# Earlier start of the vector engine's keep term for even heads in the stick-breaking attention of layer 1

A Trainium2 kernel in raw Bass, reviewed for correctness before it was run.

## The reference

~~~python
import math
import jax, jax.numpy as jnp
from jax import lax
import numpy as np
D_MODEL = 1024
BATCH = 1
SEQ = 256
DEPTH = 2
HEAD_DIM = 64
A_HEADS = D_MODEL // (4 * HEAD_DIM)
B_HEADS = D_MODEL // (2 * HEAD_DIM)
C_HEADS = D_MODEL // HEAD_DIM
A_QK = A_HEADS * 2 * HEAD_DIM
A_VW = A_HEADS * 2 * HEAD_DIM
B_W = B_HEADS * HEAD_DIM
C_W = C_HEADS * HEAD_DIM
EVEN_SPLITS = (A_QK, 2 * A_QK, 2 * A_QK + A_VW, 2 * A_QK + A_VW + B_W,
               2 * A_QK + A_VW + 2 * B_W, 2 * A_QK + A_VW + 3 * B_W)
EVEN_IN = 2 * A_QK + A_VW + 3 * B_W + B_HEADS
EVEN_OUT = A_VW + B_W
N_GROUPS = 4
N_EXPERTS = 8
TOP_K = 2
D_EXPERT = D_MODEL // 2
ROPE_THETA = 10000.0
Q_BLOCK = 128
RMS_EPS = 1e-6
FORGET_BIAS = 3.0
MAX_POS_OFFSET = 1024
kernel_name = 'hybrid_diff_fox_stickbreak_hmoe'
def rms_norm(x, g):
    xf = x.astype(jnp.float32)
    y = xf * lax.rsqrt(jnp.mean(xf * xf, axis=-1, keepdims=True) + RMS_EPS)
    return (y * g.astype(jnp.float32)).astype(x.dtype)
def rope(x, positions):
    d = x.shape[-1]
    half = d // 2
    inv = ROPE_THETA ** (-2.0 * jnp.arange(half, dtype=jnp.float32) / d)
    ang = positions.astype(jnp.float32)[..., None] * inv
    cos = jnp.cos(ang)[:, :, None, :]
    sin = jnp.sin(ang)[:, :, None, :]
    xf = x.astype(jnp.float32)
    x1, x2 = xf[..., :half], xf[..., half:]
    return jnp.concatenate([x1 * cos - x2 * sin, x2 * cos + x1 * sin], axis=-1).astype(x.dtype)
def causal_mask(i0, i1, strict):
    t = jnp.arange(i0, i1)[:, None]
    s = jnp.arange(i1)[None, :]
    return (t > s) if strict else (t >= s)
def sweep_query_blocks(block_fn, seq):
    return jnp.concatenate([block_fn(i0, i0 + Q_BLOCK) for i0 in range(0, seq, Q_BLOCK)], axis=1)
def diff_fox_mixer(h, positions, w_in, b_f, qn_a, kn_a, lam, subln_g, qn_b, kn_b, w_out, layer_idx):
    bsz, seq, _ = h.shape
    scale = HEAD_DIM ** -0.5
    proj = h @ w_in
    qa, ka, va, qb, kb, vb, fb = jnp.split(proj, list(EVEN_SPLITS), axis=-1)
    qa = rope(rms_norm(qa.reshape(bsz, seq, 2 * A_HEADS, HEAD_DIM), qn_a), positions)
    ka = rope(rms_norm(ka.reshape(bsz, seq, 2 * A_HEADS, HEAD_DIM), kn_a), positions)
    qa = qa.reshape(bsz, seq, A_HEADS, 2, HEAD_DIM)
    ka = ka.reshape(bsz, seq, A_HEADS, 2, HEAD_DIM)
    va = va.reshape(bsz, seq, A_HEADS, 2 * HEAD_DIM)
    lambda_init = 0.8 - 0.6 * math.exp(-0.3 * layer_idx)
    lam32 = lam.astype(jnp.float32)
    lam_full = (jnp.exp(jnp.sum(lam32[0] * lam32[1])) - jnp.exp(jnp.sum(lam32[2] * lam32[3]))
                + lambda_init)
    def diff_block(i0, i1):
        s = jnp.einsum('bqhcd,bkhcd->bhcqk', qa[:, i0:i1], ka[:, :i1]).astype(jnp.float32) * scale
        p = jax.nn.softmax(jnp.where(causal_mask(i0, i1, False), s, -jnp.inf), axis=-1)
        w = (p[:, :, 0] - lam_full * p[:, :, 1]).astype(va.dtype)
        return jnp.einsum('bhqk,bkhe->bqhe', w, va[:, :i1])
    o_a = sweep_query_blocks(diff_block, seq)
    o_a = rms_norm(o_a, subln_g) * (1.0 - lambda_init)
    qb = rms_norm(qb.reshape(bsz, seq, B_HEADS, HEAD_DIM), qn_b)
    kb = rms_norm(kb.reshape(bsz, seq, B_HEADS, HEAD_DIM), kn_b)
    vb = vb.reshape(bsz, seq, B_HEADS, HEAD_DIM)
    log_f = jax.nn.log_sigmoid((fb + b_f).astype(jnp.float32))
    cum_f = jnp.transpose(jnp.cumsum(log_f, axis=1), (0, 2, 1))
    def fox_block(i0, i1):
        s = (jnp.einsum('bqhd,bkhd->bhqk', qb[:, i0:i1], kb[:, :i1]).astype(jnp.float32) * scale
             + (cum_f[:, :, i0:i1, None] - cum_f[:, :, None, :i1]))
        p = jax.nn.softmax(jnp.where(causal_mask(i0, i1, False), s, -jnp.inf), axis=-1)
        return jnp.einsum('bhqk,bkhd->bqhd', p.astype(vb.dtype), vb[:, :i1])
    o_b = sweep_query_blocks(fox_block, seq)
    o = jnp.concatenate([o_a.reshape(bsz, seq, A_VW), o_b.reshape(bsz, seq, B_W)], axis=-1)
    return o @ w_out
def stick_breaking_mixer(h, w_in, w_out):
    bsz, seq, _ = h.shape
    scale = HEAD_DIM ** -0.5
    q, k, v = jnp.split(h @ w_in, 3, axis=-1)
    q = q.reshape(bsz, seq, C_HEADS, HEAD_DIM)
    k = k.reshape(bsz, seq, C_HEADS, HEAD_DIM)
    v = v.reshape(bsz, seq, C_HEADS, HEAD_DIM)
    def sb_block(i0, i1):
        z = jnp.einsum('bqhd,bkhd->bhqk', q[:, i0:i1], k[:, :i1]).astype(jnp.float32) * scale
        mask = causal_mask(i0, i1, True)
        log_beta = jax.nn.log_sigmoid(z)
        log_keep = jnp.where(mask, jax.nn.log_sigmoid(-z), 0.0)
        later = lax.cumsum(log_keep, axis=3, reverse=True) - log_keep
        a = jnp.where(mask, jnp.exp(log_beta + later), 0.0).astype(v.dtype)
        return jnp.einsum('bhqk,bkhd->bqhd', a, v[:, :i1])
    o = sweep_query_blocks(sb_block, seq)
    return o.reshape(bsz, seq, C_W) @ w_out
def hier_moe(h, w_gr, b_gr, w_er, b_er, w1, w3, w2):
    bsz, seq, d = h.shape
    hf = h.reshape(bsz * seq, d)
    g_prob = jax.nn.softmax((hf @ w_gr + b_gr).astype(jnp.float32), axis=-1)
    g_w, g_idx = lax.top_k(g_prob, 1)
    g_onehot = jax.nn.one_hot(g_idx[:, 0], N_GROUPS, dtype=jnp.float32)
    e_all = (jnp.einsum('nd,gde->nge', hf, w_er) + b_er).astype(jnp.float32)
    e_logits = jnp.einsum('nge,ng->ne', e_all, g_onehot)
    e_w, e_idx = lax.top_k(jax.nn.softmax(e_logits, axis=-1), TOP_K)
    e_w = e_w / jnp.sum(e_w, axis=-1, keepdims=True)
    within = jnp.einsum('nk,nke->ne', e_w, jax.nn.one_hot(e_idx, N_EXPERTS, dtype=jnp.float32))
    gate = ((g_onehot * g_w)[:, :, None] * within[:, None, :]).astype(h.dtype)
    y = jnp.zeros_like(hf)
    for g in range(N_GROUPS):
        hid = (jax.nn.silu(jnp.einsum('nd,edf->nef', hf, w1[g]))
               * jnp.einsum('nd,edf->nef', hf, w3[g]))
        y = y + jnp.einsum('nef,efd->nd', hid * gate[:, g, :, None], w2[g])
    return y.reshape(bsz, seq, d)
def setup_inputs(seed: int = 0) -> dict:
    key = jax.random.key(seed)
    ks = jax.random.split(key, 32)
    f32 = jnp.float32
    def nrm(k, shape, s):
        return jax.random.normal(k, shape, f32) * s
    n_even = (DEPTH + 1) // 2
    n_odd = DEPTH // 2
    D = D_MODEL
    positions = (jnp.arange(SEQ, dtype=jnp.int32)[None, :]
                 + jax.random.randint(ks[2], (BATCH, 1), 0, MAX_POS_OFFSET, dtype=jnp.int32))
    return {
        'x': nrm(ks[0], (BATCH, SEQ, D), 1.0),
        'c': nrm(ks[1], (BATCH, D), 1.0),
        'positions': positions,
        'mod_w': nrm(ks[3], (DEPTH, D, 6 * D), 0.5 * D ** -0.5),
        'mod_b': nrm(ks[4], (DEPTH, 6 * D), 0.02),
        'norm1_g': 1.0 + nrm(ks[5], (DEPTH, D), 0.02),
        'norm2_g': 1.0 + nrm(ks[6], (DEPTH, D), 0.02),
        'ev_w_in': nrm(ks[7], (n_even, D, EVEN_IN), D ** -0.5),
        'ev_b_f': FORGET_BIAS + nrm(ks[8], (n_even, B_HEADS), 0.5),
        'ev_qn_a': 1.0 + nrm(ks[9], (n_even, HEAD_DIM), 0.02),
        'ev_kn_a': 1.0 + nrm(ks[10], (n_even, HEAD_DIM), 0.02),
        'ev_lam': nrm(ks[11], (n_even, 4, HEAD_DIM), 0.1),
        'ev_subln_g': 1.0 + nrm(ks[12], (n_even, 2 * HEAD_DIM), 0.02),
        'ev_qn_b': 1.0 + nrm(ks[13], (n_even, HEAD_DIM), 0.02),
        'ev_kn_b': 1.0 + nrm(ks[14], (n_even, HEAD_DIM), 0.02),
        'ev_w_out': nrm(ks[15], (n_even, EVEN_OUT, D), EVEN_OUT ** -0.5),
        'od_w_in': nrm(ks[16], (n_odd, D, 3 * C_W), D ** -0.5),
        'od_w_out': nrm(ks[17], (n_odd, C_W, D), C_W ** -0.5),
        'moe_w_gr': nrm(ks[18], (DEPTH, D, N_GROUPS), D ** -0.5),
        'moe_b_gr': nrm(ks[19], (DEPTH, N_GROUPS), 0.01),
        'moe_w_er': nrm(ks[20], (DEPTH, N_GROUPS, D, N_EXPERTS), D ** -0.5),
        'moe_b_er': nrm(ks[21], (DEPTH, N_GROUPS, N_EXPERTS), 0.01),
        'moe_w1': nrm(ks[22], (DEPTH, N_GROUPS, N_EXPERTS, D, D_EXPERT), D ** -0.5),
        'moe_w3': nrm(ks[23], (DEPTH, N_GROUPS, N_EXPERTS, D, D_EXPERT), D ** -0.5),
        'moe_w2': nrm(ks[24], (DEPTH, N_GROUPS, N_EXPERTS, D_EXPERT, D), D_EXPERT ** -0.5),
    }
def reference(x, c, positions, mod_w, mod_b, norm1_g, norm2_g, ev_w_in, ev_b_f, ev_qn_a, ev_kn_a,
              ev_lam, ev_subln_g, ev_qn_b, ev_kn_b, ev_w_out, od_w_in, od_w_out, moe_w_gr, moe_b_gr,
              moe_w_er, moe_b_er, moe_w1, moe_w3, moe_w2):
    c_act = jax.nn.silu(c)
    for l in range(DEPTH):
        mod = c_act @ mod_w[l] + mod_b[l]
        shift1, scale1, gate1, shift2, scale2, gate2 = [m[:, None, :] for m in jnp.split(mod, 6, axis=-1)]
        h = rms_norm(x, norm1_g[l]) * (1.0 + scale1) + shift1
        if l % 2 == 0:
            e = l // 2
            mix = diff_fox_mixer(h, positions, ev_w_in[e], ev_b_f[e], ev_qn_a[e], ev_kn_a[e], ev_lam[e],
                                 ev_subln_g[e], ev_qn_b[e], ev_kn_b[e], ev_w_out[e], l)
        else:
            o = l // 2
            mix = stick_breaking_mixer(h, od_w_in[o], od_w_out[o])
        x = x + gate1 * mix
        h = rms_norm(x, norm2_g[l]) * (1.0 + scale2) + shift2
        x = x + gate2 * hier_moe(h, moe_w_gr[l], moe_b_gr[l], moe_w_er[l], moe_b_er[l],
                                 moe_w1[l], moe_w3[l], moe_w2[l])
    return x
_drawn_inputs = setup_inputs
def setup_inputs(seed=0):
    import zlib
    import numpy as np
    out = dict(_drawn_inputs(seed))
    spreads = {}
    factors = {'norm1_g': 6.726,
     'norm2_g': 3.399,
     'ev_qn_a': 8.0,
     'ev_kn_a': 8.0,
     'ev_lam': 2.701,
     'ev_subln_g': 8.0,
     'ev_qn_b': 8.0,
     'ev_kn_b': 8.0,
     'moe_b_gr': 8.0,
     'moe_b_er': 6.251}
    for name, (base, spread) in spreads.items():
        noise = np.random.default_rng([zlib.crc32(name.encode()), seed]).standard_normal(out[name].shape)
        drawn = base * np.exp(spread * noise) if base else spread * noise
        out[name] = __import__('jax').numpy.asarray(drawn.astype(out[name].dtype))
    for name, factor in factors.items():
        out[name] = (out[name] * factor).astype(out[name].dtype)
    return out
~~~

## The kernel before

This version passed the check below.

Parts that the change does not touch are left out, as marked.

~~~python
import math
from contextlib import ExitStack
import numpy as np
import concourse.bass as bass
from concourse import mybir
ALU = mybir.AluOpType
ACT = mybir.ActivationFunctionType
F32 = mybir.dt.float32
I32 = mybir.dt.int32
AX_X = mybir.AxisListType.X
P = 128
D = 1024
T = 256
TT = T // P
KC = D // P
DEPTH = 2
HD = 64
NHH = 16
GROUPS = 4
EXPERTS = 8
NE = GROUPS * EXPERTS
LOGITS = GROUPS + NE
FE = D // 2
FC = FE // P
SEATS = 32
ROUNDS = T // SEATS
QUADS = NE // 4
COL = 512
RING = 6
IN_UNITS = 6
OUT_UNITS = D // COL
FIRST, GATE1, SECOND, GATE2, NEXT, HIGH = range(6)
MOD_ROWS = ((0, 1), (2,), (3, 4), (5,), (0, 1), (0, 1))
MOD_UNITS = (2, 2, 4, 2, 4, 2)
LOW_ITEMS = 4
GATE_THEN_OUT = [(GATE2, 0), (GATE2, 1), ("out", 0), ("out", 1)]
DENSE_ORDER = [[(FIRST, 0), (FIRST, 1), (HIGH, 0), (HIGH, 1), ("in", 0), ("in", 1), (GATE1, 0), (GATE1, 1)] +
# ... lines 38 to 40 left out
DENSE_UNITS = [len(order) for order in DENSE_ORDER]
MOD_AT = [[[order.index((g, e)) for e in range(MOD_UNITS[g]) if (g, e) in order] for g in range(6)]
          for order in DENSE_ORDER]
IN_AT = [[order.index(("in", u)) for u in range(IN_UNITS)] for order in DENSE_ORDER]
OUT_AT = [[order.index(("out", u)) for u in range(OUT_UNITS)] for order in DENSE_ORDER]
BY_DVE = [[kind in ((GATE1, SECOND) if l else (NEXT,)) for kind, _ in DENSE_ORDER[l]] for l in range(DEPTH)]
PE_UNITS = [DENSE_UNITS[l] - sum(BY_DVE[l]) for l in range(DEPTH)]
EARLY_ITEMS = TT * IN_UNITS // 2
LATE_PARTS = [{0: [(6, 1)], 1: [(7, 0), (7, 1)], 2: [(8, 0), (8, 1)], 3: [(9, 0), (9, 1)],
# ... lines 50 to 53 left out
EXPERT_SLOTS = RING + 2
LATE_SUMS_BANK = 5
PAIR_UNITS = 24
LEAD_CHUNKS = 2
LEAD = LEAD_CHUNKS * FE
GATHERS = 2 + 4
LAST_PAIR = QUADS // 2 - 1
ALONE = (6, 7)
SHARED = 5
LAST_UNITS = list(range(12)) + [u for u in range(12) if u not in ALONE]
LAG = (2, 3)
SECOND_AT = 8
GATE_LOADS_AT = 9
COL_LOADS_AT = 13
ROUTER_LOADS_AT = 15
ALONE_AT = (3, 1)
APART_AT = (4, 4)
SECOND_PART_AT = (12, 2)
SECOND_COLS_AT = (13, 4)
GATE2_AT = ((14, 15), (12, 13))
ADD_SUMS_AT = (17, 1)
NEXT_AHEAD = 4
NEXT_SUMS = {0: 5, 1: 1, 2: 1, 3: 1, 4: 1, 5: 1, 6: 1, 7: 1}
PARTS = ({FIRST: 1, GATE1: 3, SECOND: 4, GATE2: 7}, {FIRST: 5, SECOND: 8, GATE2: 10})
HT_STEPS = 6
O_SQUARE_AT = 11
COPY_FIRST_FROM = 10
O_READY_AT = 13
O_TURN_AT = 14
MIXED_AT = (9, 12, 16)
O_OUT_AT = (15, 14)
QUAD_UNITS = 12
EXPERT_UNITS = QUAD_UNITS * QUADS
LAYER_UNITS = PE_UNITS[0] + EXPERT_UNITS
ATT = P + T
SCALE = HD ** -0.5
EPS = 1e-6
FAR = -1e30
ROPE_THETA = 10000.0
TWO_PI_A = 6.28125
TWO_PI_B = 2.0 ** -10 + 2.0 ** -11 + 2.0 ** -12 + 2.0 ** -13 + 2.0 ** -14 + 2.0 ** -15 + 2.0 ** -16
TWO_PI_C = float(2 * math.pi - TWO_PI_A - TWO_PI_B)
ROUNDER = 1.5 * 2.0 ** 23
PI_BELOW = 3.1415925
EXP_AND_LN = "natural_log_exp_and_others"
FIRST_SLOTS = [0, 1, 2, 3, 4, 5, 0, 1, 2, 3, 4, 5, 0, 1, 2, 0, 1, 3, 4, 2, 5, 0, 1, 3]
FREED = [4, 2, 5, 0, 1, 3]
def occupant(u, slot):
    return max(v for v in range(u) if FIRST_SLOTS[v] == slot)
def plan_slots():
# ... lines 104 to 106 left out
    for l in range(DEPTH):
        units = []
        lead = min(l, 1)
        for u in range(DENSE_UNITS[l]):
            slot = FIRST_SLOTS[u] if l == 0 else RING if u < lead else order[(u - lead) % RING]
# ... lines 112 to 121 left out
DENSE_AT, EXPERT_AT = plan_slots()
SPARE = T
# ... lines 124 to 139 left out
PAIR_FILLS = 16 * PAIR_UNITS // EXPERT_SLOTS
# ... lines 141 to 149 left out
def allocate(nc, ctx):
    m = Machine()
    def sb(name, shape, dt=F32):
        return ctx.enter_context(nc.sbuf_tensor(name, shape, dt))
    def sem(name):
        return ctx.enter_context(nc.semaphore(name))
    m.bank = [ctx.enter_context(nc.psum_tensor(f"bank{i}", [P, COL], F32)) for i in range(8)]
# ... lines 157 to 161 left out
    m.work = sb("work", [P, 8 * COL])
    m.att = sb("att", [P, 6 * ATT])
    m.slots = [m.ring[:, i, :] for i in range(RING)] + [m.work[:, :], m.tokens[:, :]]
    m.x = m.tokens[:, 0:TT * D].rearrange("p (t d) -> p t d", t=TT)
# ... lines 166 to 170 left out
    m.norm_g = sb("norm_g", [P, 2, DEPTH, KC])
    m.scale = sb("scale", [P, KC])
    m.shift = sb("shift", [P, KC])
    m.next_scale = sb("next_scale", [P, KC])
# ... lines 175 to 203 left out
    m.logits = m.att[:, 2 * D + 2 * LOGITS:2 * D + 4 * LOGITS].rearrange("p (t n) -> p t n", t=TT)
    m.sc, m.pr, m.pT = ([m.att[:, i * ATT:(i + 1) * ATT] for i in pair] for pair in ((0, 1), (2, 3), (4, 5)))
    m.pT4 = m.pT + [m.h[:, 1, T + i * ATT:T + (i + 1) * ATT] for i in range(2)]
    m.mixed = m.h[:, 0, :].rearrange("p (c t) -> p c t", c=4)
    m.c_col = sb("c_col", [P, KC])
# ... lines 209 to 216 left out
    m.eps = sb("eps", [P, 1])
    m.causal = sb("causal", [P, ATT])
    m.carry = m.causal
    m.strict = sb("strict", [P, ATT])
    m.iota = sb("iota", [P, T])
    m.iota_i = m.raw[0][:, 0:T].bitcast(I32)
# ... lines 223 to 230 left out
    m.lam_s = sb("lam_s", [P, 4])
    m.f_b = sb("f_b", [P, 8])
    m.f_t = sb("f_t", [P, 3, TT, 8])
    m.log_f = sb("log_f", [P, TT, 8])
    m.cum_q = sb("cum_q", [P, TT, 8])
    m.cum_k = m.h[:, 1, 0:T]
    m.log_f2 = m.h[:, 1, T:2 * T].rearrange("p (t h) -> p t h", t=TT)
    m.f_part = m.h[:, 1, 2 * T:3 * T]
    m.sq_sum = sb("sq_sum", [P, 8])
    m.rstd = sb("rstd", [P, 8])
    m.low = sb("low", [P, NHH, TT])
    m.row_sum = sb("row_sum", [P, NHH, TT])
    m.row_inv = sb("row_inv", [P, NHH, TT])
    m.r_w = sb("r_w", [P, DEPTH, KC, LOGITS])
    m.r_b = sb("r_b", [1, DEPTH, LOGITS])
    m.g_pick = sb("g_pick", [P, 3, TT, GROUPS])
    m.e_pick = sb("e_pick", [P, 4, TT, NE])
    m.r_arg = sb("r_arg", [P, TT, GROUPS + 1])
    m.rs = sb("rs", [P, 9, TT])
    m.gate = sb("gate", [P, TT, NE])
    m.sent = sb("sent", [P, TT, NE])
    m.weight = sb("weight", [P, NE])
    m.rank = sb("rank", [P, TT, NE + 4])
    m.most = sb("most", [P, 1])
    m.rounds_f = sb("rounds_f", [P, ROUNDS])
    m.over = sb("over", [P, ROUNDS])
    m.over_i = sb("over_i", [P, ROUNDS], I32)
    m.ring_full = [sem(f"ring_full{i}") for i in range(EXPERT_SLOTS)]
    m.alone_full = sem("alone_full")
    m.low_full = [sem(f"low_full{i}") for i in range(2)]
    m.last_full = sem("last_full")
    m.apart_full = sem("apart_full")
    m.lead_full = sem("lead_full")
    m.ring_used = sem("ring_used")
    m.mod_used = sem("mod_used")
    m.got = {n: sem(f"got_{n}") for n in ("x", "c", "small", "mod_cols", "late_cols", "gate_b", "router")}
    m.stored = sem("stored")
    m.dve_step = sem("dve_step")
    m.act_step = sem("act_step")
    m.pool_step = sem("pool_step")
    names = """low_part low_made low_ready first_b_clear consts eps_ready gate_b_clear f_clear f_pick_ready forget_pe forget_dve rows_ready c_act_done c_ready part_ready gates_summed cols_summed sums_added cols_made cols_ready row_made row_ready
        rstd_done h0_ready h1_ready hT_turned hT_dve hT_act
        proj_done proj_copied var8_ready rstd8_done qk_normed qk_turned qk_copied f_ln f_ready cum_copied
        ang_ready trig_done lam_ready lam_exp
        scored sc_moved sc_ready prob_done w_ready p_turned pT_copied pv_done o_squared o_ready oT_turned oT_copied
        out_done out_moved x_added carry_ready sb_soft sb_arg sb_exp
        router_scaled bias_made bias_ready logits_moved
        x_placed routed r_arg_ready r_exp h_chunked sent_ready ranked over_ready y_ready y1_ready more_loaded"""
    m.s = {n: sem(n) for n in names.split()}
    m.moe = {}
    for l in range(DEPTH):
        for path in ("first", "more"):
            if l and path == "first":
                m.moe[l, path] = m.moe[0, path]
                continue
            m.moe[l, path] = {n: sem(f"{n}_{path}{l}") for n in (
                "sel_made", "gate_made", "gathered", "seated_dve", "seated_act", "silu_done", "hid_ready", "turned", "turned_copied",
                "y_half", "y_copied")}
        for i in range(RING):
            m.moe[l, "more"][f"full{i}"] = sem(f"more_full{i}_{l}")
        m.moe[l, "more"]["used"] = sem(f"more_used_{l}")
        m.moe[l, "end"] = sem(f"moe_end_{l}")
    return m
def wait_used(eng, m, l, path, n, units):
    if path == "first":
        eng.wait_ge(m.ring_used, l * (LAYER_UNITS - EXPERT_UNITS) + PE_UNITS[l] + units + QUAD_UNITS * n)
    else:
        eng.wait_ge(m.moe[l, path]["used"], units + QUAD_UNITS * n)
def expert_unit(m, a, l, quad, u, halves=False):
    which, rest = divmod(u, 4)
    w = a[("moe_w1", "moe_w3", "moe_w2")[which]][l]
    v = w.rearrange("g (s j) (p k) f -> (g s) p j (k f)", s=2, p=P)[bass.ds(quad, 1)]
    if which < 2 or not halves:
        v = v[:, :, rest:rest + 1, :]
    else:
        v = v[:, :, :, rest * D:(rest + 1) * D]
    return v.rearrange("a p j n -> (a p) j n")
def unit_tile(slot, u, halves=False):
    return slot.rearrange("p (j n) -> p j n", j=4 if u >= 8 and halves else 1)
def slot_tall(m, slot):
    return m.slots[slot].rearrange("p (k n) -> p k n", k=4)
def slot_rows(m, slot):
    return m.slots[slot].rearrange("p (k n) -> p k n", k=2)
def slot_pairs(m, slot):
    return m.slots[slot].rearrange("p (k g n) -> p k g n", k=4, g=2)
def slot_wide(m, slot):
    return m.slots[slot].rearrange("p (k n) -> p k n", k=KC)
def program_sync(sp, m, a, out):
    sp.dma_start(m.c_col[:, :], a["c"].rearrange("b (p k) -> (b p) k", k=KC)).then_inc(m.got["c"], 16)
    def dense_source(l, u):
        kind, n = DENSE_ORDER[l][u]
# ... lines 322 to 356 left out
    for l in range(DEPTH):
# ... lines 358 to 394 left out
        for i in range(PAIR_UNITS):
            if i < RING:
                wait_dense(sp, m, l, DENSE_UNITS[l] - RING + i if l else occupant(DENSE_UNITS[0], FREED[i]))
            elif i == RING:
                sp.wait_ge(m.s["x_added"], TT * (2 * l + 1))
            elif i == RING + 1:
                sp.wait_ge(m.s["h_chunked"], TT * (l + 1))
# ... lines 402 to 442 left out
IN_ORDER = [[0, 1, 2, 3, 4, 5], [0, 2, 4, 1, 3, 5]]
def program_pool(pool, m):
# ... lines 445 to 468 left out
    for lo in (0, 2 * P):
        mask(m.causal[:, lo:lo + P], [[-1, P]], 1, ALU.is_ge, -FAR).then_inc(done, 1)
        mask(m.strict[:, lo:lo + P], [[-1, P]], 1, ALU.is_gt, FAR).then_inc(done, 1)
    pool.tensor_copy(m.iota[:, :], m.iota_i[:, :]).then_inc(done, 1)
    pool.tensor_copy(m.rounds_f[:, :], m.over_i[:, :]).then_inc(done, 1)
# ... lines 474 to 495 left out
    for lo, base in ((0, -1), (P, P - 1), (2 * P, -1)):
        mask(m.carry[:, lo:lo + P], [[-1, P]], 1, ALU.is_gt, 0.0, base=base).then_inc(m.s["carry_ready"], 1)
ONES_AND_IDENT = 2
CONSTS = ONES_AND_IDENT + HD // 2 + 2 + 4 + 2 + 4 + 2
# ... lines 500 to 546 left out
LATE_COLS = ((0, SECOND), (1, FIRST), (1, SECOND))
GATE_B_LOADS = 4
FIRST_LOADS = 5
SMALL_LOADS = 9
ROUTER_LOADS = DEPTH * (GROUPS + 3)
def program_tensor(pe, m):
# ... lines 553 to 709 left out
    def scores(l, hh):
# ... lines 711 to 723 left out
        if hh >= 2:
            pe.wait_ge(s["sc_moved"] if l == 0 else s["sb_arg"], hh)
        last = {}
        for t, lo, n in ((0, 0, P), (1, P, T)):
# ... lines 728 to 781 left out
    def project_out(l, half, i):
# ... lines 783 to 788 left out
        if half == 0 and i >= 2:
            pe.wait_ge(s["out_moved"], 8 * l + i - 1)
        if half == 1 and i < 2:
            pe.wait_ge(s["out_moved"], 8 * l + 3 + i)
        w = slot_tall(m, slot)
        for k in range(4):
# ... lines 795 to 797 left out
            last = pe.matmul(bank[out_bank(half, i)][:, :], chunk[:, t * P:(t + 1) * P],
                             w[:, k, u * COL:(u + 1) * COL], start=(k == 0), stop=(k == 3))
        last.then_inc(s["out_done"] if i < 3 else m.ring_used, 1)
    def attend(l):
        for step in range(NHH + LAG[l] + 1):
# ... lines 803 to 808 left out
            if w is not None:
                n = 12 * l + w
                if l == 1:
                    pe.wait_ge(s["sb_exp"], w + 1)
                elif w < 4:
                    pe.wait_ge(s["w_ready"], 2 * (w + 1))
# ... lines 815 to 856 left out
    def turn_rows(l):
        pe.wait_ge(s["bias_ready"], l + 1)
        pe.wait_ge(s["part_ready"], PARTS[l][GATE2])
        for t in range(TT):
            pe.wait_ge(s["x_added"], TT * 2 * l + t + 1)
            for k in range(KC):
                last = pe.transpose(row_turned_at(bank, k, t), m.x[:, t, k:D:KC], m.ident[:, :])
# ... lines 864 to 1075 left out
def program_scalar(act, m, a):
    s, bank = m.s, m.bank
    chain = Chain(act, m.act_step)
    def fn(out, in_, f, **kw):
        return act.activation(out, in_, f, **kw)
    def inverse_root(x, out, n):
        chain.link(fn(out, x, ACT.Ln, scale=1.0 / n, bias=m.eps[:, 0:1]))
        return fn(out, out, ACT.Exp, scale=-0.5)
    def norm_rows(l):
        act.wait_ge(s["x_added"], TT * 2 * l + 1)
        chain.link(fn(m.h[:, 0, :], m.x[:, 0, :], ACT.Square, accum_out=m.sq_sum[:, 0:1]))
        chain.link(inverse_root(m.sq_sum[:, 0:1], m.rstd[:, 0:1], D))
        copy_rows_turned(l, 0, 0)
        act.wait_ge(s["x_added"], TT * 2 * l + 2)
        chain.link(fn(m.h[:, 1, :], m.x[:, 1, :], ACT.Square, accum_out=m.sq_sum[:, 1:2]))
        copy_rows_turned(l, 1, 1)
        inverse_root(m.sq_sum[:, 1:2], m.rstd[:, 1:2], D).then_inc(s["rstd_done"], 1)
# ... lines 1093 to 1096 left out
    def norm(n):
        for t in range(TT):
            if n:
                act.wait_ge(s["x_added"], TT * (n - 1) + t + 1)
            else:
                act.wait_ge(m.got["x"], 16)
            chain.link(fn(m.h[:, t, :], m.x[:, t, :], ACT.Square, accum_out=m.sq_sum[:, t:t + 1]))
            root = inverse_root(m.sq_sum[:, t:t + 1], m.rstd[:, t:t + 1], D)
            if t == 0:
                root.then_inc(s["rstd_done"], 1)
            else:
                chain.link(root)
        fn(m.h[:, 1, :], m.x[:, 1, :], ACT.Copy, scale=m.rstd[:, 1:2]).then_inc(s["h1_ready"], 1)
    def chunk_rows(l):
        act.wait_ge(s["rstd_done"], 2 * l + 2)
        for t in range(TT):
            fn(by_chunk(m.h[:, t, :]), by_part(m.x[:, t, :]), ACT.Copy, scale=m.rstd[:, t:t + 1]).then_inc(
                s["h_chunked"], 1)
    def modulate(n, ks=range(4)):
        if n == 0 and 0 in ks:
            act.wait_ge(s["low_ready"], 1)
        else:
            act.wait_ge(s["cols_ready"], n + 1)
        scale, shift = modulation(m, n)
        for out, k in turned_pieces(m, ks):
            act.wait_ge(s["hT_turned"], TT * n + TT)
            fn(out, turned_at(bank, n, k, None), ACT.Identity, scale=scale[:, k:k + 1],
               bias=shift[:, k:k + 1]).then_inc(s["hT_act"], 1)
    def copy_row(l, i):
# ... lines 1126 to 1151 left out
    def project_early(l):
        for i in range(EARLY_ITEMS):
            copy_item(l, i)
            if l == 0 and i == 1:
                act.wait_ge(s["forget_dve"], 2)
                chain.link(fn(m.f_t[:, 1], m.f_t[:, 1], ACT.Exp, scale=-1.0))
                fn(m.f_t[:, 1], m.f_t[:, 1], ACT.Ln, bias=1.0).then_inc(s["f_ln"], 1)
            if i >= 3 and l == 0:
                copy_qk(i - 3)
# ... lines 1161 to 1173 left out
    def copy_turned_half(half):
        for t in range(TT):
            act.wait_ge(s["oT_turned"], TT * half + t + 1)
            fn(m.hT[:, 4 * half:4 * half + 4, t * P:(t + 1) * P],
               bank[o_bank(half, t)][:, :].rearrange("p (k t) -> p k t", k=4), ACT.Copy,
               scale=m.sub_g[:, 0:1] if half == 0 else 1.0).then_inc(s["oT_copied"], 1)
    def copy_mixed(lo, hi):
        act.wait_ge(s["pv_done"], 12 + 2 * hi)
# ... lines 1182 to 1184 left out
    def copy_weights(l, step):
# ... lines 1186 to 1191 left out
            act.wait_ge(s["pv_done"], n - 1)
        elif l == 1 and w >= 4 and w % 2 == 0:
            act.wait_ge(s["pv_done"], n - 2)
        pT = m.pT4[w % 4] if l else m.pT[w % 2]
        act.copy(pT[:, :], bank[2][:, 0:ATT]).then_inc(s["pT_copied"], 1)
    def square_heads():
        act.wait_ge(s["pv_done"], 4)
        for t in range(TT):
            fn(m.normed[t][:, :], bank[o_bank(0, t)][:, :], ACT.Square).then_inc(s["o_squared"], 1)
    def attend_even():
        for step in range(NHH + LAG[0]):
            late_item(0, step)
            if step >= COPY_FIRST_FROM:
                copy_weights(0, step)
            if step < NHH:
                act.wait_ge(s["sc_ready"], 2 * step + 1)
                if step >= 2:
                    if step <= 9 and step % 2:
                        act.wait_ge(s["w_ready"], 2 * (step // 2))
                    elif step <= 9:
                        act.wait_ge(s["p_turned"], min(step // 2, 4))
                    else:
                        act.wait_ge(s["p_turned"], step - 5)
                for t, lo, n in ((0, 0, P), (1, P, T)):
                    if t:
                        act.wait_ge(s["sc_ready"], 2 * step + 2)
                    fn(m.pr[step % 2][:, lo:lo + n], m.sc[step % 2][:, lo:lo + n], ACT.Exp, scale=-1.0,
                       bias=m.low[:, step, t:t + 1], accum_out=m.row_sum[:, step, t:t + 1]).then_inc(
                        s["prob_done"], 1)
            if step < COPY_FIRST_FROM:
                copy_weights(0, step)
            if step == O_SQUARE_AT:
                square_heads()
            if step == O_SQUARE_AT + 1:
                root8(8)
            if step == O_TURN_AT:
                copy_turned_half(0)
    def attend_odd():
        for step in range(NHH + LAG[1]):
            late_item(1, step)
            if step < NHH:
                b = step % 2
                act.wait_ge(s["scored"], NHH + step + 1)
                if step >= 2:
                    act.wait_ge(s["sb_arg"], step - 1)
                chain.link(fn(m.sc[b][:, :], bank[b][:, 0:ATT], ACT.Abs, scale=SCALE))
                chain.link(fn(m.sc[b][:, :], m.sc[b][:, :], ACT.Exp, scale=-1.0))
                fn(m.sc[b][:, :], m.sc[b][:, :], ACT.Ln, bias=1.0).then_inc(s["sb_soft"], 1)
            hh = step - 1
            if 0 <= hh < NHH:
                act.wait_ge(s["sb_arg"], hh + 1)
                if hh >= 2:
                    act.wait_ge(s["p_turned"], 12 + hh - 1)
                fn(m.pr[hh % 2][:, :], m.normed[hh % 2][:, 0:ATT], ACT.Exp).then_inc(s["sb_exp"], 1)
            copy_weights(1, step)
            if step in MIXED_AT:
                copy_mixed(2 * MIXED_AT.index(step), 2 * MIXED_AT.index(step) + 2)
        copy_mixed(6, 7)
        copy_mixed(7, 8)
    def route(l):
        chunk_rows(l)
        copy_row(l, 2)
        copy_row(l, 3)
        act.wait_ge(s["r_arg_ready"], 2 * (l + 1))
        fn(m.r_arg[:, :, :], m.r_arg[:, :, :], ACT.Exp).then_inc(s["r_exp"], 1)
    def quad_of_experts(l, path, n):
        e = m.moe[l, path]
        act.wait_ge(e["gathered"], GATHERS * n + 2)
        for k in range(4, KC):
            fn(m.seated[:, k, :], bank[3][:, (k - 4) * P:(k - 3) * P], ACT.Identity, scale=m.scale[:, k:k + 1],
               bias=m.shift[:, k:k + 1]).then_inc(e["seated_act"], 1)
        wait_used(act, m, l, path, n, 4)
        fn(m.silu[:, :], bank[0][:, :], ACT.Silu).then_inc(e["silu_done"], 1)
        act.wait_ge(e["turned"], n + 1)
        act.copy(m.back[:, :, :], bank[3][:, 0:TT * P].rearrange("p (t s) -> p t s", t=TT)).then_inc(
            e["turned_copied"], 1)
    def experts(l):
        with act.Fori(0, 2 * LAST_PAIR) as quad:
            quad_of_experts(l, "first", quad + QUADS * l)
        act.wait_ge(s["over_ready"], l + 1)
        with act.If(act.value_load(m.over_i[0:1, 1:2]) > 0):
            with act.Fori(1, ROUNDS) as r:
                with act.Fori(0, QUADS) as quad:
                    quad_of_experts(l, "more", (r - 1) * QUADS + quad)
        with act.Fori(2 * LAST_PAIR, QUADS) as quad:
            quad_of_experts(l, "first", quad + QUADS * l)
    first_loads(act, m, a)
    act.wait_ge(m.got["c"], 16)
    fn(m.c_act[:, :], m.c_col[:, :], ACT.Silu).then_inc(s["c_act_done"], 1)
    first_biases(act, m, a)
    for l in range(DEPTH):
# ... lines 1283 to 1286 left out
        if l == 0:
            modulate(0, (0, 1))
            modulate(0, (4, 5))
            act.wait_ge(s["ang_ready"], 2)
            fn(m.sin[:, :, :], m.ang[:, 0], ACT.Sin).then_inc(s["trig_done"], 1)
            fn(m.cos[:, :, :], m.ang[:, 1], ACT.Sin).then_inc(s["trig_done"], 1)
            act.preload_act_table_set(EXP_AND_LN)
            act.wait_ge(s["lam_ready"], 1)
            fn(m.lam_s[:, 2:4], m.lam_s[:, 0:2], ACT.Exp).then_inc(s["lam_exp"], 1)
            project_early(0)
            attend_even()
# ... lines 1298 to 1318 left out
def program_vector(dve, m):
    s, bank = m.s, m.bank
    chain = Chain(dve, m.dve_step)
    link = chain.link
    tt, ts, stt = dve.tensor_tensor, dve.tensor_scalar, dve.scalar_tensor_tensor
    def angles():
        link(dve.tensor_copy(m.pos[:, :], m.pos_i[:, :]))
# ... lines 1326 to 1329 left out
        for part in (TWO_PI_A, TWO_PI_B, TWO_PI_C):
            link(stt(ang, turns, -part, ang, ALU.mult, ALU.add))
        link(ts(t, ang, -1.0, None, ALU.mult))
        link(tt(t, t, ang, ALU.max))
        ts(r, t, -1.0, math.pi / 2, ALU.mult, ALU.add).then_inc(s["ang_ready"], 1)
        ts(ang, ang, PI_BELOW, -PI_BELOW, ALU.min, ALU.max).then_inc(s["ang_ready"], 1)
    def lambdas():
        link(tt(m.lam_t[:, :, :], m.lam_in[:, 0:4:2, :], m.lam_in[:, 1:4:2, :], ALU.mult))
        dve.tensor_reduce(m.lam_s[:, 0:2], m.lam_t[:, :, :], AX_X, ALU.add).then_inc(s["lam_ready"], 1)
        dve.wait_ge(s["lam_exp"], 1)
        init = 0.8 - 0.6 * math.exp(-0.3 * 0)
        link(stt(m.lam_s[:, 0:1], m.lam_s[:, 3:4], -init, m.lam_s[:, 2:3], ALU.add, ALU.subtract))
    def mod_part(l, group):
        if l == 1 and group in (FIRST, SECOND):
# ... lines 1344 to 1364 left out
    def sum_mods(l, group, e):
# ... lines 1366 to 1368 left out
        for i in range(4):
# ... lines 1370 to 1376 left out
            else:
                ins = stt(total, w, c, total, ALU.mult, ALU.add)
            if i < 3:
                link(ins)
# ... lines 1381 to 1385 left out
    def sum_next(j, n):
        for j in range(j, j + n):
# ... lines 1388 to 1396 left out
            else:
                ins = stt(total, w, c, total, ALU.mult, ALU.add)
            if i < 3:
                link(ins)
# ... lines 1401 to 1403 left out
    def add_gate_bias(l):
        dve.wait_ge(m.got["gate_b"], 16 * GATE_B_LOADS * (l + 1))
        total = m.gate_sum
        tt(total[0:1, 0:COL], total[0:1, 0:COL], m.gate_b[0:1, :], ALU.add).then_inc(chain.sem, 1)
        chain.n += 1
        link(tt(total[32:33, COL:D], total[32:33, COL:D], m.gate_b[32:33, :], ALU.add))
        dve.sem_inc(s["gates_summed"], 1)
    def mod_cols(l, group):
# ... lines 1412 to 1415 left out
        out, out_shift = modulation(m, 2 * l + (group == SECOND))
        link(stt(out[:, :], made[:, :, 1], 1.0, m.mod_b[:, l, scale, :], ALU.add, ALU.add))
        link(tt(out[:, :], out[:, :], m.norm_g[:, int(group == SECOND), l, :], ALU.mult))
        tt(out_shift[:, :], made[:, :, 0], m.mod_b[:, l, shift, :], ALU.add).then_inc(s["cols_ready"], 1)
# ... lines 1420 to 1423 left out
    def first_gains():
        dve.wait_ge(s["low_made"], 1)
        dve.tensor_copy(m.norm_g[:, 0, 0, :], bank[3][:, 2 * KC:3 * KC]).then_inc(chain.sem, 1)
        chain.n += 1
    def first_half(half):
        wait_dense(dve, m, 0, MOD_AT[0][HIGH if half else FIRST][1])
# ... lines 1430 to 1433 left out
        else:
            dve.wait_ge(s["low_made"], 2)
            dve.wait_ge(chain.sem, chain.n)
        made = bank[first_bank(half)][:, 0:8].rearrange("p (k i) -> p k i", i=2)
        ks = slice(4 * half, 4 * half + 4)
        link(stt(m.scale[:, ks], made[:, :, 1], 1.0, m.norm_g[:, 0, 0, ks], ALU.add, ALU.mult))
        ready = s["cols_ready" if half else "low_ready"]
        dve.tensor_copy(m.shift[:, ks], made[:, :, 0]).then_inc(ready, 1)
        dve.wait_ge(ready, 1)
        modulate(0, range(4 * half + 2, 4 * half + 4))
    def modulate(n, ks=range(4, KC)):
        scale, shift = modulation(m, n)
        for out, k in turned_pieces(m, ks):
            dve.wait_ge(s["hT_turned"], TT * n + TT)
            ts(out, turned_at(bank, n, k, None), scale[:, k:k + 1], shift[:, k:k + 1],
               ALU.mult, ALU.add).then_inc(s["hT_dve"], 1)
    def heads(ap, n):
# ... lines 1451 to 1454 left out
    def forget():
# ... lines 1456 to 1460 left out
        dve.wait_ge(s["f_ln"], 1)
        link(stt(m.log_f[:, :, :], z, 0.0, e, ALU.min, ALU.subtract))
        dve.wait_ge(s["rows_ready"], 1)
        for lo in (0, 64):
# ... lines 1465 to 1469 left out
    def norm_qk(i):
# ... lines 1471 to 1491 left out
        cos, sin = each(m.cos[:, t, :], 8), each(m.sin[:, t, :], 8)
        tt(a, x1, cos, ALU.mult).then_inc(chain.sem, 1)
        tt(b, x2, sin, ALU.mult).then_inc(chain.sem, 1)
        tt(c, x2, cos, ALU.mult).then_inc(chain.sem, 1)
        chain.n += 3
        link(tt(d, x1, sin, ALU.mult))
        link(tt(y1, a, b, ALU.subtract))
        tt(y2, c, d, ALU.add).then_inc(s["qk_normed"], 1)
        dve.wait_ge(s["qk_normed"], i + 1)
    def soften(hh):
        sc, b = m.sc[hh % 2], bank[hh % 2]
        dve.wait_ge(s["scored"], hh + 1)
        if hh >= 2:
            dve.wait_ge(s["prob_done"], 2 * (hh - 1))
        if hh < 8:
            tt(sc[:, :], b[:, 0:ATT], m.causal[:, :], ALU.add).then_inc(s["sc_moved"], 1)
        else:
            stt(sc[:, 0:P], b[:, 0:P], m.cum_q[:, 0, hh - 8:hh - 7], m.causal[:, 0:P], ALU.add, ALU.add).then_inc(
                chain.sem, 1)
            chain.n += 1
            stt(sc[:, P:ATT], b[:, P:ATT], m.cum_q[:, 1, hh - 8:hh - 7], m.causal[:, P:ATT], ALU.add,
                ALU.add).then_inc(s["sc_moved"], 1)
            dve.wait_ge(chain.sem, chain.n)
        dve.wait_ge(s["sc_moved"], hh + 1)
        dve.tensor_reduce(m.low[:, hh, 0:1], sc[:, 0:P], AX_X, ALU.min).then_inc(s["sc_ready"], 1)
        dve.tensor_reduce(m.low[:, hh, 1:2], sc[:, P:ATT], AX_X, ALU.min).then_inc(s["sc_ready"], 1)
    def subtract_parts(w):
        hh = 2 * w + 1
# ... lines 1520 to 1522 left out
        for t, lo, n in ((0, 0, P), (1, P, T)):
            p0, p1 = m.pr[0][:, lo:lo + n], m.pr[1][:, lo:lo + n]
            link(ts(p1, p1, m.row_inv[:, hh, t:t + 1], None, ALU.mult))
            stt(p0, p0, m.row_inv[:, hh - 1, t:t + 1], p1, ALU.mult, ALU.add).then_inc(s["w_ready"], 1)
    def attend_even():
        summed = NEXT_AHEAD
# ... lines 1529 to 1542 left out
            sum_next(summed, NEXT_SUMS.get(step, 0))
            summed += NEXT_SUMS.get(step, 0)
        dve.sem_inc(s["cols_summed"], 1)
        for i in range(2):
            add_out(0, 0, i)
        mod_part(1, FIRST)
        add_out(0, 0, 2)
        dve.wait_ge(s["prob_done"], 2 * NHH)
        link(dve.reciprocal(m.row_inv[:, 8:16, :], m.row_sum[:, 8:16, :]))
        dve.wait_ge(s["pv_done"], 12)
        for t in range(TT):
            tt(heads(m.h[:, t, COL:D], 8), heads(bank[o_bank(1, t)][:, :], 8), wide(m.row_inv[:, 8:16, t], HD),
               ALU.mult).then_inc(s["o_ready"], 1)
        add_out(0, 0, 3)
        scale_router(0)
        mod_cols(1, FIRST)
        copy_bias(0)
        mod_part(0, GATE2)
    def scale_router(l):
        dve.wait_ge(m.got["router"], 16 * ROUTER_LOADS)
        w = m.r_w[:, l, :, :]
        shifted = m.tmp2[:, 0:KC * LOGITS].rearrange("p (k n) -> p k n", k=KC)
        link(tt(shifted, w, wide(m.shift[:, :], LOGITS), ALU.mult))
        link(dve.tensor_reduce(m.shift_sum, shifted.rearrange("p k n -> p n k"), AX_X, ALU.add))
        tt(w, w, wide(m.scale[:, :], LOGITS), ALU.mult).then_inc(s["router_scaled"], 1)
    def copy_bias(l):
        dve.wait_ge(s["bias_made"], l + 1)
        dve.tensor_copy(m.bias, bank[2][:, COL - LOGITS:COL]).then_inc(s["bias_ready"], 1)
    def sum_squares():
        for t in range(TT):
            dve.wait_ge(s["o_squared"], t + 1)
            ins = dve.tensor_reduce(m.sq_sum[:, 4 * t:4 * t + 4], heads(m.normed[t][:, :], 4), AX_X, ALU.add)
            if t == 0:
                link(ins)
            else:
                ins.then_inc(s["var8_ready"], 1)
    def norm_heads():
        dve.wait_ge(s["rstd8_done"], 9)
        for t in range(TT):
            tt(heads(m.normed[t][:, :], 4), heads(bank[o_bank(0, t)][:, :], 4),
               wide(m.rstd[:, 4 * t:4 * t + 4], 2 * HD), ALU.mult).then_inc(s["o_ready"], 1)
    def break_stick(hh):
        b = hh % 2
        z, sp, arg, keep, kept = bank[b][:, 0:ATT], m.sc[b][:, :], m.normed[b][:, 0:ATT], m.tmp, m.tmp2
        keep, kept = keep[:, 0:ATT], kept[:, 0:ATT]
        dve.wait_ge(s["sb_soft"], hh + 1)
        link(stt(keep, z, -SCALE, m.strict[:, :], ALU.mult, ALU.min))
        link(tt(keep, keep, sp, ALU.subtract))
        link(dve.tensor_tensor_scan(backwards(kept), backwards(m.carry[:, :]), backwards(keep), 0.0,
                                    ALU.mult, ALU.add))
        if hh >= 2:
            dve.wait_ge(s["sb_exp"], hh - 1)
        stt(arg, z, SCALE, kept, ALU.mult, ALU.add).then_inc(s["sb_arg"], 1)
        dve.wait_ge(s["sb_arg"], hh + 1)
    def attend_odd():
        dve.wait_ge(s["carry_ready"], 3)
        for step in range(NHH):
            break_stick(step)
            if step == SECOND_PART_AT[1]:
                mod_part(1, SECOND)
            if step == SECOND_COLS_AT[1]:
                mod_cols(1, SECOND)
        add_first_half(1)
        add_out(1, 0, 3)
        mod_part(1, GATE2)
        scale_router(1)
        copy_bias(1)
    def wait_out(l, half, i):
        if i < 3:
            dve.wait_ge(s["out_done"], 6 * l + 3 * half + i + 1)
        else:
            wait_dense(dve, m, l, OUT_AT[l][half])
    def add_out(l, half, i):
        t, u = divmod(i, OUT_UNITS)
        cols = slice(u * COL, (u + 1) * COL)
        wait_out(l, half, i)
        dve.wait_ge(s["row_ready"], 4 * l + 2)
        tt(m.tmp[:, :], bank[out_bank(half, i)][:, :], m.gate1[:, cols], ALU.mult).then_inc(s["out_moved"], 1)
        dve.wait_ge(s["out_moved"], 8 * l + 4 * half + i + 1)
        ins = tt(m.x[:, t, cols], m.x[:, t, cols], m.tmp[:, :], ALU.add)
        if half == 1 and u == OUT_UNITS - 1:
            ins.then_inc(s["x_added"], 1)
        else:
            link(ins)
    def add_first_half(l):
        for i in range(3):
            add_out(l, 0, i)
    def add_attention(l):
        for t in range(TT):
            for u in range(OUT_UNITS):
                add_out(l, 1, OUT_UNITS * t + u)
            dve.wait_ge(s["x_added"], TT * 2 * l + t + 1)
        for t in range(TT):
            dve.wait_ge(s["hT_turned"], TT * (2 * l + 1) + t + 1)
# ... lines 1637 to 1646 left out
    def route(l):
# ... lines 1648 to 1651 left out
        for t in range(TT):
            stt(logits[:, t, :], bank[2][:, LOGITS * t:LOGITS * (t + 1)], m.rstd[:, t:t + 1], m.bias, ALU.mult,
                ALU.add).then_inc(s["logits_moved"], 1)
        dve.wait_ge(s["logits_moved"], TT * (l + 1))
# ... lines 1656 to 1665 left out
        first_of(e_log, rs[:, 2, :], NE, hot1, tmp)
        link(stt(e_log, hot1, FAR, e_log, ALU.mult, ALU.add))
        link(dve.tensor_reduce(rs[:, 3, :], e_log, AX_X, ALU.max))
        first_of(e_log, rs[:, 3, :], NE, hot2, tmp)
# ... lines 1670 to 1673 left out
        counts = bank[1][:, 0:TT * NE].rearrange("p (t n) -> p t n", t=TT)
        link(stt(m.rank[:, :, 0:NE], counts, 1.0, m.sent[:, :, :], ALU.add, ALU.mult))
        seat_tokens(m.moe[l, "first"], slice(0, 4), m.iota[:, 0:SEATS])
        dve.wait_ge(s["r_exp"], l + 1)
# ... lines 1678 to 1696 left out
    def quad_of_experts(l, path, n, quad, seats_made, seats):
# ... lines 1698 to 1704 left out
        for k in range(4):
            ts(m.seated[:, k, :], bank[2][:, k * P:(k + 1) * P], m.scale[:, k:k + 1], m.shift[:, k:k + 1],
               ALU.mult, ALU.add).then_inc(e["seated_dve"], 1)
        dve.wait_ge(e["silu_done"], n + 1)
# ... lines 1709 to 1722 left out
    def experts(l):
# ... lines 1724 to 1738 left out
        for half in range(OUT_UNITS):
            dve.wait_ge(m.moe[l, "end"], half + 1)
            for t in range(TT if l + 1 < DEPTH else 1):
# ... lines 1742 to 1744 left out
                elif half == OUT_UNITS - 1:
                    ins.then_inc(s["x_added"], 1)
                else:
                    link(ins)
# ... lines 1749 to 1806 left out
_INS = ['x', 'c', 'positions', 'mod_w', 'mod_b', 'norm1_g', 'norm2_g', 'ev_w_in', 'ev_b_f', 'ev_qn_a', 'ev_kn_a',
        'ev_lam', 'ev_subln_g', 'ev_qn_b', 'ev_kn_b', 'ev_w_out', 'od_w_in', 'od_w_out', 'moe_w_gr', 'moe_b_gr',
        'moe_w_er', 'moe_b_er', 'moe_w1', 'moe_w3', 'moe_w2']
_OUTS = [((1, T, D), 'float32')]
def kernel(**inputs):
# ... lines 1812 to 1817 left out
    for name in _INS:
        arr = _np.ascontiguousarray(inputs[name])
        arrays[f"in_{name}_dram"] = arr
        args[name] = nc.dram_tensor(f"in_{name}_dram", arr.shape, _mybir.dt.from_np(arr.dtype),
                                    kind="ExternalInput").ap()
    shape, dtype = _OUTS[0]
    out = nc.dram_tensor("out_0_dram", shape, _mybir.dt.from_np(_np.dtype(dtype)), kind="ExternalOutput").ap()
# ... lines 1825 to 1828 left out
~~~

## The change

In the odd layer, the Vector engine used to wait for ScalarE's whole Abs, Exp, Ln sequence before it touched a head's scores. The first vector step only needs the raw scores in PSUM, so for even heads it is moved ahead of the wait on `sb_soft`. A new semaphore, `sb_abs`, is raised by the Abs pass once it has read the bank. The vector step then runs beside ScalarE's Exp and Ln, and odd heads keep the old order.

~~~diff
--- before.py
+++ after.py
@@ -272,9 +272,9 @@
         rstd_done h0_ready h1_ready hT_turned hT_dve hT_act
         proj_done proj_copied var8_ready rstd8_done qk_normed qk_turned qk_copied f_ln f_ready cum_copied
         ang_ready trig_done lam_ready lam_exp
         scored sc_moved sc_ready prob_done w_ready p_turned pT_copied pv_done o_squared o_ready oT_turned oT_copied
-        out_done out_moved x_added carry_ready sb_soft sb_arg sb_exp
+        out_done out_moved x_added carry_ready sb_abs sb_soft sb_arg sb_exp
         router_scaled bias_made bias_ready logits_moved
         x_placed routed r_arg_ready r_exp h_chunked sent_ready ranked over_ready y_ready y1_ready more_loaded"""
     m.s = {n: sem(n) for n in names.split()}
     m.moe = {}
@@ -1233,9 +1233,14 @@
                 b = step % 2
                 act.wait_ge(s["scored"], NHH + step + 1)
                 if step >= 2:
                     act.wait_ge(s["sb_arg"], step - 1)
-                chain.link(fn(m.sc[b][:, :], bank[b][:, 0:ATT], ACT.Abs, scale=SCALE))
+                size = fn(m.sc[b][:, :], bank[b][:, 0:ATT], ACT.Abs, scale=SCALE)
+                if b == 0:
+                    size.then_inc(s["sb_abs"], 1)
+                    act.wait_ge(s["sb_abs"], step // 2 + 1)
+                else:
+                    chain.link(size)
                 chain.link(fn(m.sc[b][:, :], m.sc[b][:, :], ACT.Exp, scale=-1.0))
                 fn(m.sc[b][:, :], m.sc[b][:, :], ACT.Ln, bias=1.0).then_inc(s["sb_soft"], 1)
             hh = step - 1
             if 0 <= hh < NHH:
@@ -1584,10 +1589,14 @@
     def break_stick(hh):
         b = hh % 2
         z, sp, arg, keep, kept = bank[b][:, 0:ATT], m.sc[b][:, :], m.normed[b][:, 0:ATT], m.tmp, m.tmp2
         keep, kept = keep[:, 0:ATT], kept[:, 0:ATT]
+        if b == 0:
+            dve.wait_ge(s["sb_abs"], hh // 2 + 1)
+            link(stt(keep, z, -SCALE, m.strict[:, :], ALU.mult, ALU.min))
         dve.wait_ge(s["sb_soft"], hh + 1)
-        link(stt(keep, z, -SCALE, m.strict[:, :], ALU.mult, ALU.min))
+        if b:
+            link(stt(keep, z, -SCALE, m.strict[:, :], ALU.mult, ALU.min))
         link(tt(keep, keep, sp, ALU.subtract))
         link(dve.tensor_tensor_scan(backwards(kept), backwards(m.carry[:, :]), backwards(keep), 0.0,
                                     ALU.mult, ALU.add))
         if hh >= 2:
~~~

## The check

The check is the build for the chip, then a run in the instruction-level simulator with its race detector on. The run must end, and the outputs must be finite and agree with the reference within bounds. The ways it can end:

A. it passes
B. a data race: two accesses to the same memory (SBUF, PSUM or DRAM) that nothing orders, a PSUM bank conflict among them
C. a semaphore race: a wait that different increments can meet, or an increment or clear that is not ordered with a wait and can change what the wait sees
D. deadlock or hang: instructions wait on each other for ever, whether the build finds the cycle, the simulator stops, or the run times out
E. NaN or inf turns up in an output or on the way
F. wrong values: finite, but they differ from the reference by more than the check allows
G. a read of memory that was never written or still holds another tile's data, or an access out of bounds
H. the build refuses the kernel: no space, an operand or instruction that the hardware rules do not allow, or a check of the builder such as low-precision accumulation
I. the chip stops the program with an error

## The review, before the run

**PSUM banks 0 and 1.** This is the main risk, because `keep` for even heads now reads `bank[0]` earlier.
- The only ScalarE instruction that reads the bank for a head is the Abs. `size.then_inc(s["sb_abs"], 1)` is attached to that instruction, so it fires at completion.
- VectorE runs `dve.wait_ge(s["sb_abs"], hh // 2 + 1)` before its read, so the two readers of `bank[0]` do not overlap.
- Exp and Ln work in place on `m.sc[b]` in SBUF. ScalarE's next score read is `bank[1]`, and its weight copies read `bank[2]`.
- TensorE's write is covered transitively. ScalarE waits `scored` ≥ NHH+step+1 before Abs, and Abs precedes `sb_abs`.
- For the next overwrite, `scores` waits on `sb_arg` ≥ hh. That increment sits on VectorE's last read of `z`, so both reads of `z` come before it.
- If the shown `last = {}` means two heads are scored together, the wait covers both previous heads, and bank 1 may still be filling while bank 0 is read. They are different banks.

**Counts of `sb_abs`.**
- `attend_odd` runs once, for layer 1. Even steps 0, 2, …, 14 give eight increments.
- ScalarE waits for `step // 2 + 1`, which is 1 to 8. VectorE waits for `hh // 2 + 1`, also 1 to 8.
- One engine increments, and it waits on each increment before the next. No wait can be met by the wrong head's increment.

**ScalarE's read after write on `m.sc[b]`.**
- The PSUM and Vector pages of the Trainium skill put completion on the producing instruction and say that a same-engine dependent read needs a wait.
- Even steps have that wait through `act.wait_ge(s["sb_abs"], step // 2 + 1)`. Odd steps keep `chain.link(size)`.
- The ScalarE chain has eight fewer increments, but the visible code keeps its target in the Python counter `chain.n`, which is advanced only where the increment is made.

**VectorE's scratch.**
- `keep` is `m.tmp`. Its previous reader is head hh−1's scan, which is linked.
- `kept` is read by the `arg` instruction, which is followed by `dve.wait_ge(s["sb_arg"], hh + 1)`.
- The early write of `keep` is linked before `tt(keep, keep, sp, ALU.subtract)`. The read of `sp` still follows `sb_soft` ≥ hh+1.
- Exactly one of the two branches writes `keep`, so the number of VectorE links is unchanged.
- `mod_part` runs after head 12, before the unchanged odd head 13. `mod_cols` runs after head 13, before head 14, and its visible instructions do not touch `tmp`.
- `m.tmp` could alias another buffer in the lines left out. The new order drops only the Exp and Ln of that head from what precedes the write, and both touch only `m.sc`.

**Other buffers.**
- Abs overwrites `m.sc[b]` only after `sb_arg` ≥ step−1, so head step−2 has finished with it.
- `m.normed` and `m.pr` keep their waits on `sb_arg`, `sb_exp` and `p_turned`.
- `m.strict` and `m.carry` are built long before, and the `carry_ready` wait still stands.

**Deadlock.** `sb_abs` for head hh needs only what `sb_soft` needed, `scored` and older `sb_arg` values among it. VectorE gives the older `sb_arg` values before it reaches head hh, and TensorE gives `scored`. ScalarE's wait on `sb_arg` for head hh−1 comes at the end of step hh, and VectorE does not need anything later to finish that head. No cycle appears.

**Build.** One semaphore is added. The visible allocation counts 152 before and 153 after: 27 single and loading ones, 76 named, 49 for the experts. The chip has 256 per core, of which some are reserved. The instruction's shapes and operands are unchanged, with one PSUM tensor input.

**Numerics.** The expression and its inputs are identical; only the time changes.

The place that deserves the least trust is the early read of `bank[0]` together with the hidden body of `scores`. The previous version's Abs already read that bank at an earlier point, so the new read adds no demand on TensorE.

Chances: A 92%, B 3%, C 1%, D 1%, E 0.5%, F 1%, G 0.5%, H 1%, I 0%.

Forecast: A

## The result

The version passed the check.

## An earlier try

An earlier version of this change failed with a data race:

~~~text
PsumBankConflict: PSUM bank conflict (core 0): DVE READ(bank0) and the earlier Activation READ(bank0) both use PSUM bank 0, partitions 0-31, and nothing orders them: the earlier instruction is Activation instruction #196 and engine DVE is only synchronized with Activation instructions through #192. Two engines may not access one 2048-byte PSUM bank within the same 32-partition quadrant at the same time, reads included and whether or not their bytes overlap (here partitions 0-127 on Activation and 0-127 on DVE): the bank is one single-ported RAM per partition and the hardware does not arbitrate. On trn2 the NEFF runs to completion and NRT reports TRAINIUM_NC_ERROR_TYPE_PSUM_COLLISION (NRT_EXEC_COMPLETED_WITH_ERR, code 1004), a colliding read can return corrupted data and a colliding Activation or DVE write is mostly dropped; measured for every pairing of a PE write, an Activation read or write and a DVE read or write in one block, clean across quadrants and across banks. Order the two with a semaphore wait, or put them on different banks. (neuron-cc's scheduler fences such pairs, in a pass concourse does not run; Tile serializes the accesses to each PSUM bank.)
[cut]
~~~

From that version to this one:

~~~diff
--- before.py
+++ after.py
@@ -267,19 +267,19 @@
     m.stored = sem("stored")
     m.dve_step = sem("dve_step")
     m.act_step = sem("act_step")
     m.pool_step = sem("pool_step")
     names = """low_part low_made low_ready first_b_clear consts eps_ready gate_b_clear f_clear f_pick_ready forget_pe forget_dve rows_ready c_act_done c_ready part_ready gates_summed cols_summed sums_added cols_made cols_ready row_made row_ready
         rstd_done h0_ready h1_ready hT_turned hT_dve hT_act
         proj_done proj_copied var8_ready rstd8_done qk_normed qk_turned qk_copied f_ln f_ready cum_copied
         ang_ready trig_done lam_ready lam_exp
         scored sc_moved sc_ready prob_done w_ready p_turned pT_copied pv_done o_squared o_ready oT_turned oT_copied
-        out_done out_moved x_added carry_ready kept_low sb_soft sb_arg sb_exp
+        out_done out_moved x_added carry_ready sb_abs sb_soft sb_arg sb_exp
         router_scaled bias_made bias_ready logits_moved
         x_placed routed r_arg_ready r_exp h_chunked sent_ready ranked over_ready y_ready y1_ready more_loaded"""
     m.s = {n: sem(n) for n in names.split()}
     m.moe = {}
     for l in range(DEPTH):
         for path in ("first", "more"):
             if l and path == "first":
                 m.moe[l, path] = m.moe[0, path]
                 continue
@@ -1228,19 +1228,24 @@
                 copy_turned_half(0)
     def attend_odd():
         for step in range(NHH + LAG[1]):
             late_item(1, step)
             if step < NHH:
                 b = step % 2
                 act.wait_ge(s["scored"], NHH + step + 1)
                 if step >= 2:
                     act.wait_ge(s["sb_arg"], step - 1)
-                chain.link(fn(m.sc[b][:, :], bank[b][:, 0:ATT], ACT.Abs, scale=SCALE))
+                size = fn(m.sc[b][:, :], bank[b][:, 0:ATT], ACT.Abs, scale=SCALE)
+                if b == 0:
+                    size.then_inc(s["sb_abs"], 1)
+                    act.wait_ge(s["sb_abs"], step // 2 + 1)
+                else:
+                    chain.link(size)
                 chain.link(fn(m.sc[b][:, :], m.sc[b][:, :], ACT.Exp, scale=-1.0))
                 fn(m.sc[b][:, :], m.sc[b][:, :], ACT.Ln, bias=1.0).then_inc(s["sb_soft"], 1)
             hh = step - 1
             if 0 <= hh < NHH:
                 act.wait_ge(s["sb_arg"], hh + 1)
                 if hh >= 2:
                     act.wait_ge(s["p_turned"], 12 + hh - 1)
                 fn(m.pr[hh % 2][:, :], m.normed[hh % 2][:, 0:ATT], ACT.Exp).then_inc(s["sb_exp"], 1)
             copy_weights(1, step)
@@ -1577,27 +1582,26 @@
             else:
                 ins.then_inc(s["var8_ready"], 1)
     def norm_heads():
         dve.wait_ge(s["rstd8_done"], 9)
         for t in range(TT):
             tt(heads(m.normed[t][:, :], 4), heads(bank[o_bank(0, t)][:, :], 4),
                wide(m.rstd[:, 4 * t:4 * t + 4], 2 * HD), ALU.mult).then_inc(s["o_ready"], 1)
     def break_stick(hh):
         b = hh % 2
-        z, sp, arg, kept = bank[b][:, 0:ATT], m.sc[b][:, :], m.normed[b][:, 0:ATT], m.tmp2[:, 0:ATT]
-        keep = m.raw[b][:, 0:ATT]
+        z, sp, arg, keep, kept = bank[b][:, 0:ATT], m.sc[b][:, :], m.normed[b][:, 0:ATT], m.tmp, m.tmp2
+        keep, kept = keep[:, 0:ATT], kept[:, 0:ATT]
         if b == 0:
-            dve.wait_ge(s["scored"], NHH + hh + 2)
-            for i in range(2):
-                stt(m.raw[i][:, 0:ATT], bank[i][:, 0:ATT], -SCALE, m.strict[:, :], ALU.mult, ALU.min).then_inc(
-                    s["kept_low"], 1)
-        dve.wait_ge(s["kept_low"], hh + 1)
+            dve.wait_ge(s["sb_abs"], hh // 2 + 1)
+            link(stt(keep, z, -SCALE, m.strict[:, :], ALU.mult, ALU.min))
         dve.wait_ge(s["sb_soft"], hh + 1)
+        if b:
+            link(stt(keep, z, -SCALE, m.strict[:, :], ALU.mult, ALU.min))
         link(tt(keep, keep, sp, ALU.subtract))
         link(dve.tensor_tensor_scan(backwards(kept), backwards(m.carry[:, :]), backwards(keep), 0.0,
                                     ALU.mult, ALU.add))
         if hh >= 2:
             dve.wait_ge(s["sb_exp"], hh - 1)
         stt(arg, z, SCALE, kept, ALU.mult, ALU.add).then_inc(s["sb_arg"], 1)
         dve.wait_ge(s["sb_arg"], hh + 1)
     def attend_odd():
         dve.wait_ge(s["carry_ready"], 3)
~~~

## Which parts matter

Each of these was run through the same check:

- the change without its part at lines 1237 to 1237 (from `chain.link(fn(m.sc[b][:, :], bank[b][:, 0:ATT], ACT.Abs, scale=SCALE))`) of the kernel before: deadlocked ("DeadlockException: Deadlock detected! / simulate(): machine quiescent with 25 timeline(s) still parked — deadlock: /   core 0 I-2638: parked on DeviceAcquire { device: Engine { engine: PE, component: WAIT_STAGE }, role: OTHER, parts: DeviceParts { mask: 65535, mode: 0 } }")
- the change without its part at lines 1588 to 1589 (from `dve.wait_ge(s["sb_soft"], hh + 1)`) of the kernel before: passed the check

## Why

**Bank 0 between ScalarE and VectorE.** This is the riskiest place, and an earlier try decides it.
- In that try, VectorE waited on `dve.wait_ge(s["scored"], NHH + hh + 2)` and then read both banks. `scored` says that TensorE's scores are there. It says nothing about ScalarE's Abs, which reads the same bank.
- The tool reported `DVE READ(bank0)` against an earlier `Activation READ(bank0)`, with VectorE synchronized through #192 and the read at #196. No count here ties #196 to a head, but the Abs is the read of that bank visible in `attend_odd`. Both were reads, and the report says `reads included`. The Trainium skill's PSUM page gives the same rule per bank and quadrant.
- The new version puts `size.then_inc(s["sb_abs"], 1)` on the Abs itself and has VectorE run `dve.wait_ge(s["sb_abs"], hh // 2 + 1)`. ScalarE has then finished with bank 0 for that head.
- ScalarE's next Abs on bank 0 is two steps later. It waits `act.wait_ge(s["sb_arg"], step - 1)`, which for step hh+2 is `sb_arg` ≥ hh+1. VectorE raises that on its last read of `z`.

**The counts.** `sb_abs` is raised at steps 0, 2, …, 14, eight times, since `if step < NHH:` excludes the trailing steps. Both waits ask for 1 to 8. Waiting for `hh // 2` would be met one even head too soon and reopen the conflict (not run).

**ScalarE's own dependence.** Exp reads `m.sc[b]`, which Abs writes. On even steps `act.wait_ge(s["sb_abs"], step // 2 + 1)` replaces the chain link. The run with VectorE's part left out keeps this half and passed, so replacing the link alone passes the check. Keeping the increment but dropping ScalarE's wait would leave that read without its wait (not run).

**Increment and wait belong together.** With the ScalarE part left out, the run deadlocked.
- In code order, ScalarE's Abs for head 0 ends in `chain.link` and raises no `sb_abs`. VectorE then reaches `dve.wait_ge(s["sb_abs"], hh // 2 + 1)` for head 0, which needs 1.
- No instruction raises it, so `sb_arg` never reaches 1. ScalarE's later wait on `sb_arg` for head 0 and TensorE's `sb_arg` wait in `scores` stay shut.
- The message names only a parked PE device. The chain above is read from the code.

**Scratch and values.** `keep` is `m.tmp`. For an even head after head 0, the previous head's scan, its last reader, is linked, and VectorE waits for that head's `sb_arg`. The `if b == 0:` and `if b:` branches write `keep` once per head with the same expression. `sp` is still read after `dve.wait_ge(s["sb_soft"], hh + 1)`. Moving that read up with the rest would read `m.sc` before Ln is done (not run).

**What other ScalarE work is skipped.** ScalarE's earlier instructions precede Abs in its queue. Waiting for Abs instead of Ln gives up order only against that head's Exp and Ln, and both work in `m.sc[b]`.

**Not settled.** No run shows whether the early start saves time, or whether odd heads could use the same scheme. The passing run covers the hidden bodies of `scores` and `late_item`, but the text does not show why they are safe.

## On a chip

The detector found no unordered bank 0 reads in the passing run; on the chip this rests on `sb_abs` and `sb_arg` firing when the instructions that carry them complete, which the Trainium skill's PSUM page states for increments attached to an engine instruction. Whether the early start gains time, and how close ScalarE's Abs, Exp and Ln come to the reference on silicon, is shown by nothing here.

## The review in hindsight

The forecast was right. The deciding step was the first one: the increment "is attached to that instruction, so it fires at completion", together with VectorE's wait before its read. The earlier try failed exactly where that order was absent, so the review put the risk in the right place. Closing the even-step dependence of Exp on Abs separately was also borne out, since that half alone passed.

One real flaw: "`mod_part` runs after head 12, before the unchanged odd head 13. `mod_cols` runs after head 13". The code tests `SECOND_PART_AT[1]` and `SECOND_COLS_AT[1]`. With `SECOND_PART_AT = (12, 2)` and `SECOND_COLS_AT = (13, 4)` these are 2 and 4. The review used the layer 0 entries. The conclusion survives, because heads 3 and 5, which follow, are odd and keep the old order. Had either index been odd, the work would have stood in front of an early even head and `m.tmp` would have needed a closer look.

The review's reuse argument for `bank[0]` named TensorE's overwrite and left ScalarE's next Abs to the `m.sc` paragraph. ScalarE's `sb_arg` wait there covers the bank as well as `m.sc`.

## What to carry to other kernels

When a PSUM read is moved ahead of an old wait, list every engine that reads that bank, not only the one that writes it: two reads on different engines can collide too, in one bank and quadrant, and a wait on the producer does not order them. Put the increment on the other reader's own instruction and wait for it, and check that every engine's next access to the bank waits for the moved read in turn. When one semaphore takes over from a chain link, check that it serves both the same-engine dependence and the cross-engine one, and that every wait has an increment to meet it.
